# Transpose of the squared-ReLU activations in both MLPs moved from TensorE and PSUM to VectorE 32x32 block transposes in SBUF, with new semaphores, new transpose-use counts and a later load of the layer-norm bias row

A Trainium2 kernel in raw Bass, reviewed for correctness before it was run.

## The reference

~~~python
import math
import jax, jax.numpy as jnp
from jax import lax
import numpy as np
D_MODEL = 2048
BATCH = 1
SEQ = 256
DEPTH = 2
CHUNK = 64
N_MIXERS = 2
N_ATTN_LAYERS = (DEPTH + 1) // 2
N_SGU_LAYERS = DEPTH // 2
HEAD_DIM = 64
N_HEADS = D_MODEL // HEAD_DIM
N_KV_HEADS = 4
GROUP = N_HEADS // N_KV_HEADS
Q_WIDTH = N_HEADS * HEAD_DIM
KV_WIDTH = N_KV_HEADS * HEAD_DIM
QKV_WIDTH = Q_WIDTH + 2 * KV_WIDTH
WINDOW = 128
WINDOW_CHUNKS = WINDOW // CHUNK
BAND = WINDOW_CHUNKS * CHUNK
ROT_DIM = HEAD_DIM // 4
ROPE_THETA = 500000.0
NEG_INF = -1e30
SGU_BLOCK = 128
SGU_WIDTH = D_MODEL
SGU_GROUPS = 8
SGU_GROUP_DIM = SGU_WIDTH // SGU_GROUPS
D_FF = 4 * D_MODEL
NORM_EPS = 1e-6
POS_OFFSET_MAX = 65536
kernel_name = "hybrid_swa_sink_gmlp_trunk"
def rms_norm(x, g):
    xf = x.astype(jnp.float32)
    y = xf * lax.rsqrt(jnp.mean(xf * xf, axis=-1, keepdims=True) + NORM_EPS)
    return (y * g.astype(jnp.float32)).astype(x.dtype)
def partial_rotary(t, cos, sin):
    half = ROT_DIM // 2
    tr = t[..., :ROT_DIM].astype(jnp.float32)
    t1, t2 = tr[..., :half], tr[..., half:]
    rot = jnp.concatenate([t1 * cos - t2 * sin, t2 * cos + t1 * sin], axis=-1)
    return jnp.concatenate([rot.astype(t.dtype), t[..., ROT_DIM:]], axis=-1)
def chunk_band(t):
    parts = []
    for s in range(WINDOW_CHUNKS - 1, -1, -1):
        if s == 0:
            parts.append(t)
        else:
            pad = [(0, 0), (s, 0)] + [(0, 0)] * (t.ndim - 2)
            parts.append(jnp.pad(t[:, :-s], pad))
    return jnp.concatenate(parts, axis=2)
def sliding_window_sink_attention(h, positions, w_qkv, w_o, sinks):
    B, S, _ = h.shape
    n_chunks = S // CHUNK
    qkv = h @ w_qkv
    q = qkv[..., :Q_WIDTH].reshape(B, S, N_HEADS, HEAD_DIM)
    k = qkv[..., Q_WIDTH:Q_WIDTH + KV_WIDTH].reshape(B, S, N_KV_HEADS, HEAD_DIM)
    v = qkv[..., Q_WIDTH + KV_WIDTH:].reshape(B, S, N_KV_HEADS, HEAD_DIM)
    inv_freq = ROPE_THETA ** (-jnp.arange(0, ROT_DIM, 2, dtype=jnp.float32) / ROT_DIM)
    ang = positions.astype(jnp.float32)[..., None] * inv_freq
    cos = jnp.cos(ang)[:, :, None, :]
    sin = jnp.sin(ang)[:, :, None, :]
    q = partial_rotary(q, cos, sin)
    k = partial_rotary(k, cos, sin)
    q = q.reshape(B, n_chunks, CHUNK, N_KV_HEADS, GROUP, HEAD_DIM).astype(jnp.float32)
    kb = chunk_band(k.reshape(B, n_chunks, CHUNK, N_KV_HEADS, HEAD_DIM)).astype(jnp.float32)
    vb = chunk_band(v.reshape(B, n_chunks, CHUNK, N_KV_HEADS, HEAD_DIM)).astype(jnp.float32)
    shift_j = (WINDOW_CHUNKS - 1) - jnp.arange(BAND) // CHUNK
    valid = jnp.arange(n_chunks)[:, None] >= shift_j[None, :]
    scale = 1.0 / math.sqrt(HEAD_DIM)
    scores = jnp.einsum('bcqkgd,bcjkd->bckgqj', q, kb) * scale
    scores = jnp.where(valid[None, :, None, None, None, :], scores, NEG_INF)
    sink = sinks.astype(jnp.float32).reshape(1, 1, N_KV_HEADS, GROUP, 1, 1)
    m = jnp.maximum(jnp.max(scores, axis=-1, keepdims=True), sink)
    p = jnp.exp(scores - m)
    probs = p / (jnp.sum(p, axis=-1, keepdims=True) + jnp.exp(sink - m))
    o = jnp.einsum('bckgqj,bcjkd->bcqkgd', probs, vb)
    o = o.reshape(B, S, Q_WIDTH).astype(h.dtype)
    return o @ w_o
def chunked_spatial_gating(h, w_in, ln_g, ln_b, w_s, b_s):
    B, S, _ = h.shape
    z = jax.nn.gelu(h @ w_in)
    u, v = z[..., :SGU_WIDTH], z[..., SGU_WIDTH:]
    vf = v.astype(jnp.float32)
    mu = jnp.mean(vf, axis=-1, keepdims=True)
    var = jnp.mean(jnp.square(vf - mu), axis=-1, keepdims=True)
    vn = (vf - mu) * lax.rsqrt(var + NORM_EPS) * ln_g.astype(jnp.float32) + ln_b.astype(jnp.float32)
    vn = vn.reshape(B, S // SGU_BLOCK, SGU_BLOCK, SGU_GROUPS, SGU_GROUP_DIM)
    cidx = jnp.arange(SGU_BLOCK) // CHUNK
    mask = cidx[None, :] <= cidx[:, None]
    ws = jnp.where(mask[None], w_s.astype(jnp.float32), 0.0)
    sv = jnp.einsum('gij,bnjgc->bnigc', ws, vn) + b_s.astype(jnp.float32).T[:, :, None]
    gated = u.astype(jnp.float32) * sv.reshape(B, S, SGU_WIDTH)
    return gated.astype(h.dtype) @ w_out_placeholder_guard(w_s, gated) if False else None
def w_out_placeholder_guard(a, b):
    return a
def sgu_mixer(h, w_in, ln_g, ln_b, w_s, b_s, w_out):
    B, S, _ = h.shape
    z = jax.nn.gelu(h @ w_in)
    u, v = z[..., :SGU_WIDTH], z[..., SGU_WIDTH:]
    vf = v.astype(jnp.float32)
    mu = jnp.mean(vf, axis=-1, keepdims=True)
    var = jnp.mean(jnp.square(vf - mu), axis=-1, keepdims=True)
    vn = (vf - mu) * lax.rsqrt(var + NORM_EPS) * ln_g.astype(jnp.float32) + ln_b.astype(jnp.float32)
    vn = vn.reshape(B, S // SGU_BLOCK, SGU_BLOCK, SGU_GROUPS, SGU_GROUP_DIM)
    cidx = jnp.arange(SGU_BLOCK) // CHUNK
    mask = cidx[None, :] <= cidx[:, None]
    ws = jnp.where(mask[None], w_s.astype(jnp.float32), 0.0)
    sv = jnp.einsum('gij,bnjgc->bnigc', ws, vn) + b_s.astype(jnp.float32).T[:, :, None]
    gated = u.astype(jnp.float32) * sv.reshape(B, S, SGU_WIDTH)
    return gated.astype(h.dtype) @ w_out
def squared_relu_mlp(h, w_up, w_down):
    return jnp.square(jax.nn.relu(h @ w_up)) @ w_down
def setup_inputs(seed: int = 0) -> dict:
    key = jax.random.key(seed)
    ks = jax.random.split(key, 16)
    f32 = jnp.float32
    x = jax.random.normal(ks[0], (BATCH, SEQ, D_MODEL), f32)
    offsets = jax.random.randint(ks[1], (BATCH, 1), 0, POS_OFFSET_MAX, dtype=jnp.int32)
    positions = offsets + jnp.arange(SEQ, dtype=jnp.int32)[None, :]
    norm_gains = 1.0 + 0.05 * jax.random.normal(ks[2], (DEPTH, 4, D_MODEL), f32)
    attn_w_qkv = jax.random.normal(ks[3], (N_ATTN_LAYERS, D_MODEL, QKV_WIDTH), f32) * D_MODEL ** -0.5
    attn_w_o = jax.random.normal(ks[4], (N_ATTN_LAYERS, Q_WIDTH, D_MODEL), f32) * Q_WIDTH ** -0.5
    attn_sinks = jax.random.normal(ks[5], (N_ATTN_LAYERS, N_HEADS), f32)
    sgu_w_in = jax.random.normal(ks[6], (N_SGU_LAYERS, D_MODEL, 2 * SGU_WIDTH), f32) * D_MODEL ** -0.5
    sgu_ln_g = 1.0 + 0.05 * jax.random.normal(ks[7], (N_SGU_LAYERS, SGU_WIDTH), f32)
    sgu_ln_b = 0.02 * jax.random.normal(ks[8], (N_SGU_LAYERS, SGU_WIDTH), f32)
    sgu_w_s = jax.random.normal(ks[9], (N_SGU_LAYERS, SGU_GROUPS, SGU_BLOCK, SGU_BLOCK), f32) * SGU_BLOCK ** -0.5
    sgu_b_s = 0.1 * jax.random.normal(ks[10], (N_SGU_LAYERS, SGU_GROUPS, SGU_BLOCK), f32)
    sgu_w_out = jax.random.normal(ks[11], (N_SGU_LAYERS, SGU_WIDTH, D_MODEL), f32) * SGU_WIDTH ** -0.5
    mlp_w_up = jax.random.normal(ks[12], (DEPTH, D_MODEL, D_FF), f32) * D_MODEL ** -0.5
    mlp_w_down = jax.random.normal(ks[13], (DEPTH, D_FF, D_MODEL), f32) * D_FF ** -0.5
    return {"x": x, "positions": positions, "norm_gains": norm_gains,
            "attn_w_qkv": attn_w_qkv, "attn_w_o": attn_w_o, "attn_sinks": attn_sinks,
            "sgu_w_in": sgu_w_in, "sgu_ln_g": sgu_ln_g, "sgu_ln_b": sgu_ln_b,
            "sgu_w_s": sgu_w_s, "sgu_b_s": sgu_b_s, "sgu_w_out": sgu_w_out,
            "mlp_w_up": mlp_w_up, "mlp_w_down": mlp_w_down}
def reference(x, positions, norm_gains, attn_w_qkv, attn_w_o, attn_sinks,
              sgu_w_in, sgu_ln_g, sgu_ln_b, sgu_w_s, sgu_b_s, sgu_w_out,
              mlp_w_up, mlp_w_down):
    h = x
    for i in range(DEPTH):
        g = norm_gains[i]
        j = i // N_MIXERS
        a = rms_norm(h, g[0])
        if i % N_MIXERS == 0:
            a = sliding_window_sink_attention(a, positions, attn_w_qkv[j], attn_w_o[j], attn_sinks[j])
        else:
            a = sgu_mixer(a, sgu_w_in[j], sgu_ln_g[j], sgu_ln_b[j], sgu_w_s[j], sgu_b_s[j], sgu_w_out[j])
        h = h + rms_norm(a, g[1])
        c = squared_relu_mlp(rms_norm(h, g[2]), mlp_w_up[i], mlp_w_down[i])
        h = h + rms_norm(c, g[3])
    return h
_drawn_inputs = setup_inputs
def setup_inputs(seed=0):
    import zlib
    import numpy as np
    out = dict(_drawn_inputs(seed))
    spreads = {}
    factors = {'attn_sinks': 6.809, 'sgu_ln_b': 5.769}
    for name, (base, spread) in spreads.items():
        noise = np.random.default_rng([zlib.crc32(name.encode()), seed]).standard_normal(out[name].shape)
        drawn = base * np.exp(spread * noise) if base else spread * noise
        out[name] = __import__('jax').numpy.asarray(drawn.astype(out[name].dtype))
    for name, factor in factors.items():
        out[name] = (out[name] * factor).astype(out[name].dtype)
    return out
~~~

## The kernel before

This version passed the check below.

Parts that the change does not touch are left out, as marked.

~~~python
import math
from contextlib import ExitStack, contextmanager
import numpy as np
import concourse.bass as bass
from concourse import mybir
F32 = mybir.dt.float32
F32R = mybir.dt.float32r
I32 = mybir.dt.int32
ALU = mybir.AluOpType
ACT = mybir.ActivationFunctionType
AX_X = mybir.AxisListType.X
P = 128
SEQ = 256
TOK = SEQ // P
D = 2048
KB = D // P
COL = 512
NB = D // COL
SLAB_KB = 2
SLAB = SLAB_KB * COL
RAW_SLOTS = 4
SLOTS = 8
LEAD = 3
PAIRS = KB // SLAB_KB // 2
QUARTERS = 4
HEADS, HD, KVH = 32, 64, 4
GROUP = HEADS // KVH
PAIRED = GROUP // 2
CHUNK = 64
ROT = HD // 4
HALF = ROT // 2
THETA = 500000.0
SG = 8
SGD = D // SG
EPS = 1e-6
SCALE = 1.0 / math.sqrt(HD)
UNIT = [(0, 0), (1, 0), (2, 0), (0, 1), (1, 1), (2, 1), (3, 0), (3, 1)]
UNITS = len(UNIT)
B_KV, B_Q, B_WO = 0, 1, 5
B_MLP0 = B_WO + NB
B_V = B_MLP0 + 2 * NB * QUARTERS
B_U, B_OUT = B_V + NB, B_V + 2 * NB
B_MLP1 = B_V + 3 * NB
BLOCKS = B_MLP1 + 2 * NB * QUARTERS
T_MLP0 = 2 * UNITS
T_V = T_MLP0 + 2 * NB * QUARTERS
T_U = T_V + UNITS
T_MLP1 = T_U + 2 * NB + UNITS
TWO_PI = 2 * math.pi
PI_1 = 6.28125
PI_2 = float(np.float32(math.floor((TWO_PI - PI_1) * 2.0 ** 19) / 2.0 ** 19))
PI_3 = float(np.float32(TWO_PI - PI_1 - PI_2))
ROUNDER = 1.5 * 2.0 ** 23
PI_MAX = float(np.nextafter(np.float32(math.pi), np.float32(0)))
class Chain:
    def __init__(self, eng, sem):
        self.eng, self.sem, self.n = eng, sem, 0
    def link(self, ins):
        self.n = self.n + 1
        ins.then_inc(self.sem, 1)
        self.eng.wait_ge(self.sem, self.n)
# ... lines 62 to 68 left out
def trunk(nc, x, positions, gains, w_qkv, w_o, sinks, w_in, ln_g, ln_b, w_s, b_s, w_out, w_up, w_down, out):
    ctx = ExitStack()
    with ctx:
        def sb(name, shape, dt=F32):
            return ctx.enter_context(nc.sbuf_tensor(name, shape, dt))
        def bank(name):
            return ctx.enter_context(nc.psum_tensor(name, [P, COL], F32))
        def sem(name):
            return ctx.enter_context(nc.semaphore(name))
# ... lines 78 to 117 left out
        p_sum = sb("p_sum", [P, 2, PAIRED])
        den = sb("den", [P, 2, PAIRED])
        r_den = sb("r_den", [P, 2, PAIRED])
        stats = sb("stats", [P, TOK, NB, 6])
        moments = sb("moments", [P, TOK, 2])
        yf = y[:, :, :].rearrange("p t n -> p (t n)")
        k_sb = yf[:, 0:1024].rearrange("p (t n) -> p t n", t=TOK)
        kT = yf[:, 1024:2048].rearrange("p (g n) -> p g n", g=KVH)
        qT = yf[:, 2048:3072].rearrange("p (c h n) -> p c h n", c=4, h=PAIRED)
        k_cur = yf[:, 3072:3072 + SEQ]
        probs = [buf[:, 0:1024].rearrange("p (b n) -> p b n", b=2) for buf in (work, gain)]
        pT = work[:, 1024:2048].rearrange("p (b n) -> p b n", b=2)
        v_band = work[:, 2048:2816].rearrange("p (v n) -> p v n", v=3)
        v_cur = work[:, 2816:3008].rearrange("p (v n) -> p v n", v=3)
        ws_raw = s[:, :, :].rearrange("p t (g n) -> p (t g) n", n=P)
        lnb = work[:, 0:D]
        wsT = work[:, D:D + SG * P].rearrange("p (g n) -> p g n", g=SG)
        acc = [bank("acc0"), bank("acc1")]
        tb = [bank("t0"), bank("t1")]
        scores = ctx.enter_context(nc.psum_tensor("scores", [P, 2, COL], F32))
        sc = [scores[:, 0, :], scores[:, 1, :]]
        ob = [bank("o0"), bank("o1")]
        junk = ob[1]
        x_landed = [sem(f"x_landed{i}") for i in range(UNITS)]
        gains_landed = sem("gains_landed")
        pos_landed = sem("pos_landed")
        sinks_landed = sem("sinks_landed")
        ws_landed = sem("ws_landed")
        row_landed = [sem(f"row_landed{i}") for i in range(6)]
        slab_landed = [sem(f"slab_landed{i}") for i in range(RAW_SLOTS)]
        out_stored = sem("out_stored")
        consts_made = sem("consts_made")
        zeros_made = sem("zeros_made")
        pos_cast = sem("pos_cast")
        pos_filled = sem("pos_filled")
        hi_made = sem("hi_made")
        lo_made = sem("lo_made")
        slab_used = sem("slab_used")
        half_done = sem("half_done")
        acc_free = sem("acc_free")
        t_filled = sem("t_filled")
        t_hi = sem("t_hi")
        t_lo = sem("t_lo")
        h_ready = sem("h_ready")
        squared = sem("squared")
        y_squared = sem("y_squared")
        y_scaled = sem("y_scaled")
        norm_sum = sem("norm_sum")
        norm_mean = sem("norm_mean")
        norm_root = sem("norm_root")
        norm_done = sem("norm_done")
        small_filled = sem("small_filled")
        small_copied = sem("small_copied")
        angles_made = sem("angles_made")
        sincos_made = sem("sincos_made")
        qkv_evac = sem("qkv_evac")
        rotated = sem("rotated")
        kt_filled = sem("kt_filled")
        kt_copied = sem("kt_copied")
        qt_filled = sem("qt_filled")
        qt_copied_act = sem("qt_copied_act")
# ... lines 179 to 190 left out
        normed = sem("normed")
        gates_made = sem("gates_made")
        gates_ready = sem("gates_ready")
        gated = sem("gated")
        out_ready = sem("out_ready")
        dve_chain = sem("dve_chain")
        block = ctx.enter_context(nc.Block())
        def at_least(eng, sem_, value):
            if not isinstance(value, int) or value > 0:
                eng.wait_ge(sem_, value)
        def product_done(eng, blk, t):
            if t == 0:
                eng.wait_ge(half_done, blk + 1)
            else:
                eng.wait_ge(slab_used, (blk + 1) * (2 * PAIRS))
        def keys(c):
            return (CHUNK, 0) if c == 0 else (2 * CHUNK, (c - 1) * CHUNK)
        def slab_ahead(blk, i):
            i = i + 2 * LEAD
            return (blk, i) if i < 2 * PAIRS else (blk + 1, i - 2 * PAIRS)
        @block.sync
        def _(sp):
            def load_x(n):
                pair, t = UNIT[n]
                f = slice(pair * COL, (pair + 1) * COL)
                sp.dma_start(h[:, t, f], x[0].rearrange("(t p) n -> p t n", p=P)[:, t, f]).then_inc(x_landed[n], 16)
            def load_block(blk, w, col, kb0=0, slabs=range(2 * PAIRS)):
                rows = w.rearrange("(k p) n -> p k n", p=P)
                for i in slabs:
                    at_least(sp, lo_made, blk * (2 * PAIRS) + (i + 1 - RAW_SLOTS))
                    src = rows[:, bass.ds(kb0 + i * SLAB_KB, SLAB_KB), bass.ds(col, COL)]
                    sp.dma_start(w_raw[:, i % RAW_SLOTS, :].rearrange("p (k n) -> p k n", k=SLAB_KB), src
                                 ).then_inc(slab_landed[i % RAW_SLOTS], 16)
            def load_mlp(base, layer):
                for q0, q1 in ((0, 1), (1, QUARTERS)):
                    with sp.Fori(q0, q1) as q:
                        with sp.Fori(0, NB) as j:
# ... lines 228 to 246 left out
            for n in range(UNITS):
                t, c = n // NB, n % NB
                f = slice(c * COL, (c + 1) * COL)
                sp.wait_ge(out_ready, n + 1)
                sp.dma_start(out[0, t * P:(t + 1) * P, f], h[:, t, f]).then_inc(out_stored, 16)
            sp.wait_ge(out_stored, 16 * UNITS)
        @block.gpsimd
        def _(pool):
            nc.gpsimd.memset(ident[:, :], 0.0).then_inc(consts_made, 1)
            pool.wait_ge(consts_made, 1)
            nc.gpsimd.affine_select(out=ident[:, :], in_=ident[:, :], compare_op=ALU.not_equal, fill=1.0,
                                    base=0, pattern=[[-1, P]], channel_multiplier=1).then_inc(consts_made, 1)
            for i in range(HALF):
                f = float(np.float32(THETA) ** np.float32(-2.0 * i / ROT))
                nc.gpsimd.memset(freq[:, i:i + 1], f).then_inc(consts_made, 1)
            def load_row(n, dst, row):
                pool.dma_start(dst, row.partition_broadcast(P)).then_inc(row_landed[n], 16)
            pool.wait_ge(pt_filled, 2 * KVH)
            load_row(0, gain[:, :], gains[0, 1])
            pool.dma_start(bs_rows[:, :], b_s[0]).then_inc(ws_landed, 16)
            pool.wait_ge(y_scaled, 2 * NB)
            load_row(1, gain[:, :], gains[0, 3])
            load_row(3, lnb, ln_b[0])
            nc.gpsimd.memset(wsT[CHUNK:P, :, 0:CHUNK], 0.0).then_inc(ws_masked, 1)
            pool.wait_ge(y_scaled, 4 * NB)
            pool.wait_ge(h_ready, 2 * UNITS)
            load_row(2, gain[:, :], ln_g[0])
            pool.dma_start(ws_raw, w_s[0].rearrange("g i j -> i g j")).then_inc(ws_landed, 16)
            pool.wait_ge(normed, 2 * NB)
            load_row(4, gain[:, :], gains[1, 1])
            pool.wait_ge(y_scaled, 6 * NB)
            load_row(5, gain[:, :], gains[1, 3])
        @block.tensor
        def _(pe):
            def multiply_slab(blk, x_hi, x_lo, i, t, bank=acc):
                if i == 0 and not (isinstance(blk, int) and blk <= B_Q):
                    pe.wait_ge(acc_free, blk * 2 + (t - 1))
                if t == 0:
                    pe.wait_ge(lo_made, blk * (2 * PAIRS) + (i + 1))
                for k in range(SLAB_KB):
                    kb = i * SLAB_KB + k
                    tok = slice(t * P, (t + 1) * P)
                    col = slice(k * COL, (k + 1) * COL)
                    w1, w2 = w_hi[:, i % SLOTS, col], w_lo[:, i % SLOTS, col]
                    nc.tensor.matmul(bank[t][:, :], lhsT=x_hi[:, kb, tok], rhs=w1, start=(kb == 0), stop=False)
# ... lines 292 to 296 left out
                elif i == 2 * PAIRS - 1:
                    last.then_inc(half_done, 1)
            def multiply(blk, x_hi, x_lo, pair, t, between=None):
                multiply_slab(blk, x_hi, x_lo, 2 * pair, t)
                if between:
                    between()
                multiply_slab(blk, x_hi, x_lo, 2 * pair + 1, t)
            def transpose_s(t, use, ready, count):
                pe.wait_ge(ready, count)
                at_least(pe, t_lo, (use - 1) * 4)
# ... lines 307 to 309 left out
            def transpose_unit(n, use0, first_layer=False):
# ... lines 311 to 319 left out
                last.then_inc(t_filled, 1)
            def last_block(blk, use0=None):
                for pair in (0, 1):
                    for t in range(TOK):
# ... lines 324 to 335 left out
            def first_block(blk, use0, first_layer=False):
# ... lines 337 to 345 left out
                for step, (t, i) in enumerate(order):
                    pe.wait_ge(t_lo, (use0 + UNIT.index((i // 2, t))) * 4 + (i % 2 + 1) * SLAB_KB)
                    multiply_slab(blk, a_hi, a_lo, i, t, sc if first_layer else acc)
                    if step in units:
                        transpose_unit(units[step], use0, first_layer)
                h_base[0] += 0 if first_layer else UNITS
            h_base = [0]
            def plain_block(blk, x_hi, x_lo, hooks=None, between=None):
                for pair in range(PAIRS):
                    for half in range(TOK):
# ... lines 356 to 399 left out
            def attend(blk, g, x_hi, x_lo, in_o=False):
                transpose_q(g, 0)
                steps = {
                    (0, 0): [lambda: transpose_q(g, 1), lambda: score(g, 0)],
                    (1, 0): [lambda: score(g, 1)],
                    (1, 1): [lambda: transpose_p(g, 0)],
                    (2, 0): [lambda: weigh_v(g, 0)],
                    (2, 1): [lambda: transpose_p(g, 1)],
                    (3, 0): [lambda: weigh_v(g, 1)],
                }
                between = {}
                if in_o:
                    steps[2, 1] += [lambda: pe.wait_ge(o_lo, 2 * KVH - 1)]
                    between[3, 0] = lambda: weigh_v(g, 1)
                    steps[3, 0] = [lambda: pe.wait_ge(o_lo, 2 * KVH)]
                plain_block(blk, x_hi, x_lo, steps, between)
            def mlp(base, layer, use0, then):
                def up_to_b(q, j, t):
                    use = q * (2 * NB) + j * 2 + (use0 + UNITS + t)
                    transpose_s(t, use, squared, q * (2 * NB) + j * 2 + (2 * NB * QUARTERS * layer + t + 1))
                def both(q, j):
                    return {(0, 0): [lambda: up_to_b(q, j, 0)], (0, 1): [lambda: up_to_b(q, j, 1)]}
                def quarter(q, blk, first, then=None, last=False):
                    if first:
                        first_block(blk, use0)
                    else:
                        plain_block(blk, a_hi, a_lo)
                    with pe.Fori(1, NB) as j:
                        plain_block(blk + j, a_hi, a_lo, both(q, j - 1))
                    down(q, blk + NB, 0, both(q, NB - 1))
                    with pe.Fori(1, NB - 1 if last else NB) as j:
                        down(q, blk + (NB + j), j, None)
                    if last:
                        last_block(blk + 2 * NB - 1, then)
                def down(q, blk, j, hooks):
                    for pair in range(PAIRS):
                        if hooks and pair == PAIRS - 1:
                            pe.wait_ge(t_lo, q * (8 * NB) + 4 * (use0 + UNITS + 2 * NB))
                        for half in range(TOK):
                            multiply(blk, b_hi, b_lo, pair, half)
                            for step in (hooks or {}).get((pair, half), ()):
                                step()
                quarter(0, base, True)
                with pe.Fori(1, QUARTERS - 1) as q:
                    quarter(q, q * (2 * NB) + base, False)
                quarter(QUARTERS - 1, base + (QUARTERS - 1) * 2 * NB, False, then, True)
            pe.wait_ge(zeros_made, 1)
            idle_products(5)
            pe.wait_ge(consts_made, 2)
            pe.wait_ge(gains_landed, 16)
            nc.tensor.transpose(ob[0][:, 0:P], gain_rows[:, :], ident[:, :]).then_inc(small_filled, 1)
            first_block(B_KV, 0, first_layer=True)
            def transpose_k(t):
                pe.wait_ge(rotated, 1)
                for g in range(KVH):
                    last = nc.tensor.transpose(tb[t][:, g * P:(g + 1) * P], k_sb[:, t, g * P:(g + 1) * P],
                                               ident[:, :])
                last.then_inc(kt_filled, 1)
            plain_block(B_Q, a_hi, a_lo, {(1, 0): [lambda: transpose_k(0)], (1, 1): [lambda: transpose_k(1)]})
            pe.wait_ge(kt_copied, 2)
            with pe.Fori(0, KVH - 1) as g:
                attend(g + (B_Q + 1), g, a_hi, a_lo)
            pe.wait_ge(o_lo, 2 * (KVH - 1))
            attend(B_WO, KVH - 1, b_hi, b_lo, in_o=True)
# ... lines 464 to 498 left out
            def gated_ready():
                pe.wait_ge(t_lo, 4 * (T_U + 2 * NB))
            plain_block(B_OUT, b_hi, b_lo, {(0, 0): [lambda: u_to_b(NB - 1, 0)],
                                            (0, 1): [lambda: u_to_b(NB - 1, 1)],
# ... lines 503 to 508 left out
        def _(act):
            def split_slab(blk, i):
                act.wait_ge(slab_landed[i % RAW_SLOTS],
                            blk * (32 * PAIRS // RAW_SLOTS) + 16 * (i // RAW_SLOTS + 1))
                at_least(act, slab_used, blk * (2 * PAIRS) + (i + 1 - SLOTS))
                nc.scalar.activation(w_hi[:, i % SLOTS, :], w_raw[:, i % RAW_SLOTS, :], ACT.Copy).then_inc(hi_made, 1)
            def split_slabs(blk, pair):
                for i in (2 * pair, 2 * pair + 1):
                    split_slab(blk, i)
            def split_next(blk, *slabs):
                for i in slabs:
                    if not (isinstance(blk, int) and blk == BLOCKS - 1 and i + 2 * LEAD >= 2 * PAIRS):
# ... lines 521 to 523 left out
            def split_unit(n, use0, norm):
# ... lines 525 to 530 left out
                last.then_inc(t_hi, 1)
            def split_s(t, use, kb0):
                act.wait_ge(t_filled, use + 1)
                nc.scalar.activation(b_hi[:, bass.ds(kb0, 4), t * P:(t + 1) * P],
                                     tb[t][:, :].rearrange("p (k n) -> p k n", k=4), ACT.Copy).then_inc(t_hi, 1)
            def take_root(tok=slice(0, TOK)):
                norms[0] += 1
                act.wait_ge(norm_mean, norms[0])
                nc.scalar.activation(root[:, tok], mean_sq[:, tok], ACT.Sqrt).then_inc(norm_root, 1)
            norms = [0]
            def square_h(t, part):
                f = slice(part * D // 2, (part + 1) * D // 2)
                nc.scalar.activation(b_hi[:, 8 * part + 4 * t:8 * part + 4 * t + 4, :].rearrange("p k n -> p (k n)"),
                                     h[:, t, f], ACT.Square, accum_out=pre_ssq[:, part, t:t + 1]).then_inc(norm_sum, 1)
            def first_block(blk, use0, norm, evac, layer0=False):
                h0 = h_seen[0]
                h_seen[0] += 0 if layer0 else UNITS
                def square(t, part):
                    if layer0:
                        for pair in (2 * part, 2 * part + 1):
                            act.wait_ge(x_landed[UNIT.index((pair, t))], 16)
                    else:
                        act.wait_ge(h_ready, h0 + UNIT.index((2 * part + 1, t)) + 1)
                    square_h(t, part)
                if layer0:
# ... lines 556 to 588 left out
            h_seen = [0]
            def read_out(blk, t, dst, func):
                product_done(act, blk, t)
                return nc.scalar.activation(dst, acc[t][:, :], func, scale=r_in[:, t:t + 1])
            def square_y(blk, j, t, n):
                act.wait_ge(acc_free, blk * 2 + (t + 1))
                at_least(act, y_squared, j * TOK + (n + t))
                nc.scalar.activation(junk[:, :], y[:, t, bass.ds(j * COL, COL)], ACT.Square,
                                     accum_out=ssq[:, t, bass.ds(j, 1)]).then_inc(y_squared, 1)
            def product_to_y(base, j, n=None):
                for pair in range(PAIRS):
                    split_ahead(base + j, pair)
                if n is not None:
                    for t in range(TOK):
                        square_y(base + j, j, t, n)
            def last_block(blk, n, then=None):
                for pair in range(PAIRS - 1):
                    split_ahead(blk, pair)
                square_y(blk, NB - 1, 0, n)
                take_root(slice(0, 1))
                if then:
                    split_unit(0, *then)
                    split_unit(1, *then)
                square_y(blk, NB - 1, 1, n)
                take_root(slice(1, 2))
            def mlp(base, layer, use0, n, then):
                def up_tile(blk, t):
                    read_out(blk, t, s[:, t, :], ACT.Relu).then_inc(acc_free, 1)
                    act.wait_ge(acc_free, blk * 2 + (t + 1))
                    nc.scalar.activation(s[:, t, :], s[:, t, :], ACT.Square).then_inc(squared, 1)
                def up_evac(blk):
                    for t in range(TOK):
                        up_tile(blk, t)
                def up_splits(q, j):
                    for t in range(TOK):
                        split_s(t, q * (2 * NB) + j * 2 + (use0 + UNITS + t), j * 4)
                def quarter(q, blk, first, last):
                    if first:
                        first_block(blk, use0, 4 * layer + 2, lambda t: up_tile(blk, t))
                    else:
                        for pair in range(PAIRS):
                            split_ahead(blk, pair)
                        up_evac(blk)
                    with act.Fori(1, NB) as j:
                        split_ahead(blk + j, 0)
                        up_splits(q, j - 1)
                        for pair in range(1, PAIRS):
                            split_ahead(blk + j, pair)
                        up_evac(blk + j)
                    split_ahead(blk + NB, 0)
                    up_splits(q, NB - 1)
                    for pair in range(1, PAIRS):
                        split_ahead(blk + NB, pair)
                    if last:
                        for t in range(TOK):
                            square_y(blk + NB, 0, t, n)
                    if last:
                        with act.Fori(1, NB - 1) as j:
                            product_to_y(blk + NB, j, n)
                        last_block(blk + 2 * NB - 1, n, then)
                    else:
                        with act.Fori(1, NB) as j:
                            product_to_y(blk + NB, j)
                quarter(0, base, True, False)
                with act.Fori(1, QUARTERS - 1) as q:
                    quarter(q, q * (2 * NB) + base, False, False)
                quarter(QUARTERS - 1, base + (QUARTERS - 1) * 2 * NB, False, True)
            act.dma_start(gain_rows[:, :], gains.rearrange("l i (k p) -> (l i k) p", p=P)).then_inc(gains_landed, 16)
            act.dma_start(pos_i[:, :], positions[0].rearrange("(t p) -> t p", p=P)).then_inc(pos_landed, 16)
            act.wait_ge(consts_made, 2)
            nc.scalar.activation(warm[:, :], ident[:, 0:1], ACT.Sqrt)
            act.wait_ge(small_filled, 1)
            nc.scalar.activation(gain_cols[:, :], ob[0][:, 0:P], ACT.Copy).then_inc(small_copied, 1)
            act.wait_ge(small_copied, 1)
            def kv_evac(t):
# ... lines 664 to 673 left out
            def q_evac(blk, t):
                read_out(blk, t, s[:, t, :], ACT.Copy).then_inc(acc_free, 1)
            split_ahead(B_Q, 0)
            split_ahead(B_Q, 1)
# ... lines 678 to 741 left out
            def v_tile(j, t):
                read_out(j + B_V, t, y[:, t, bass.ds(j * COL, COL)], ACT.Gelu_apprx_tanh).then_inc(acc_free, 1)
            def v_evac(j):
                for t in range(TOK):
# ... lines 746 to 757 left out
            for i in range(2):
                full = sc[i][:, :].rearrange("p (g n) -> p g n", g=4)
                nc.scalar.activation(wsT[0:CHUNK, 4 * i:4 * i + 4, :], full[0:CHUNK], ACT.Copy)
                nc.scalar.activation(wsT[CHUNK:P, 4 * i:4 * i + 4, CHUNK:P], full[CHUNK:P, :, CHUNK:P],
                                     ACT.Copy).then_inc(small_copied, 1)
            act.wait_ge(small_filled, 3)
            nc.scalar.activation(bs_cols[:, :], ob[0][:, 0:SG], ACT.Copy).then_inc(small_copied, 1)
            for pair in range(1, PAIRS):
                split_ahead(B_U, pair)
# ... lines 767 to 787 left out
        def _(dve):
# ... lines 789 to 791 left out
            def split_slab(blk, i):
                dve.wait_ge(hi_made, blk * (2 * PAIRS) + (i + 1))
                nc.vector.tensor_tensor(w_lo[:, i % SLOTS, :], w_raw[:, i % RAW_SLOTS, :],
                                        w_hi[:, i % SLOTS, :].bitcast(F32), ALU.subtract).then_inc(lo_made, 1)
            def split_slabs(blk, pair):
                for i in (2 * pair, 2 * pair + 1):
                    split_slab(blk, i)
            def split_next(blk, *slabs):
                for i in slabs:
                    if not (isinstance(blk, int) and blk == BLOCKS - 1 and i + 2 * LEAD >= 2 * PAIRS):
                        split_slab(*slab_ahead(blk, i))
            def split_ahead(blk, pair):
                split_next(blk, 2 * pair, 2 * pair + 1)
            def split_unit(n, use0, norm):
                pair, t = UNIT[n]
                dve.wait_ge(t_hi, use0 + n + 1)
                for k in range(4):
                    kb = 4 * pair + k
                    tok = slice(t * P, (t + 1) * P)
                    nc.vector.scalar_tensor_tensor(
                        out=a_lo[:, kb, tok], in0=tb[n % 2][:, k * P:(k + 1) * P],
                        scalar=gain_cols[:, norm * KB + kb:norm * KB + kb + 1],
                        in1=a_hi[:, kb, tok].bitcast(F32), op0=ALU.mult, op1=ALU.subtract).then_inc(t_lo, 1)
            def split_s(t, use, kb0):
                dve.wait_ge(t_hi, use + 1)
                at = (slice(None), bass.ds(kb0, 4), slice(t * P, (t + 1) * P))
                nc.vector.tensor_tensor(b_lo[at], tb[t][:, :].rearrange("p (k n) -> p k n", k=4),
                                        b_hi[at].bitcast(F32), ALU.subtract).then_inc(t_lo, 4)
            def update_h(n, done=h_ready):
                pair, t = UNIT[n]
                f = slice(pair * COL, (pair + 1) * COL)
                last = pair == NB - 1
                nc.vector.scalar_tensor_tensor(out=h[:, t, f], in0=s[:, t, :] if last else y[:, t, f],
                                               scalar=r_out[:, t:t + 1],
                                               in1=h[:, t, f], op0=ALU.mult, op1=ALU.add).then_inc(done, 1)
            def mean(tok=slice(0, TOK)):
                norms[0] += 1
                nc.vector.tensor_scalar(mean_sq[:, tok], sum_sq[:, tok], 1.0 / D, EPS, ALU.mult, ALU.add
                                        ).then_inc(norm_mean, 1)
            def inverse(dst, tok=slice(0, TOK)):
                dve.wait_ge(norm_root, norms[0])
                nc.vector.reciprocal(dst[:, tok], root[:, tok]).then_inc(norm_done, 1)
            def first_block(blk, use0, norm, layer0=False):
                def update(n):
# ... lines 836 to 873 left out
            def tile_to_y(blk, j, add, t):
                dst = y[:, t, bass.ds(j * COL, COL)]
                product_done(dve, blk, t)
                if add:
                    nc.vector.tensor_tensor(dst, acc[t][:, :], dst, ALU.add).then_inc(acc_free, 1)
                else:
                    nc.vector.tensor_copy(dst, acc[t][:, :]).then_inc(acc_free, 1)
            def to_y(blk, j, add):
                for t in range(TOK):
                    tile_to_y(blk, j, add, t)
            def scale_y(j, t, n):
                dst = y[:, t, bass.ds(j * COL, COL)]
                dve.wait_ge(y_squared, j * TOK + (n + t + 1))
                nc.vector.tensor_tensor(dst, dst, gain[:, bass.ds(j * COL, COL)], ALU.mult).then_inc(y_scaled, 1)
            def scale_to_s(blk, t):
                dve.wait_ge(acc_free, 2 * blk + t + 1)
                nc.vector.tensor_tensor(s[:, t, :], y[:, t, D - COL:D], gain[:, D - COL:D], ALU.mult
                                        ).then_inc(y_scaled, 1)
            def product_to_y(blk0, j, add, n=None):
                for pair in range(PAIRS):
                    split_ahead(blk0 + j, pair)
                to_y(blk0 + j, j, add)
                if n is not None:
                    for t in range(TOK):
                        scale_y(j, t, n)
            def finish_y(blk0, add, n, then=None):
                with dve.Fori(1, NB - 1) as j:
                    product_to_y(blk0, j, add, n)
# ... lines 902 to 904 left out
                for t in range(TOK):
# ... lines 906 to 908 left out
                    tile_to_y(blk, NB - 1, add, t)
                    if not (t == 1 and then):
                        scale_to_s(blk, t)
                    else:
                        split_unit(1, *then)
                    dve.wait_ge(y_squared, n + 2 * (NB - 1) + t + 1)
                    link(nc.vector.tensor_reduce(sum_sq[:, tok], ssq[:, t, :], AX_X, ALU.add))
                    mean(tok)
                    if t == 1 and then:
                        scale_to_s(blk, t)
                    inverse(r_out, tok)
                    dve.wait_ge(norm_done, norms[0])
                    dve.wait_ge(y_scaled, n + 2 * (NB - 1) + t + 1)
                    for unit in range(3 * t, 3 * t + (3 if t == 0 or not then else 1)):
                        update_h(unit, h_ready if then else out_ready)
                    if not then:
                        update_h(UNIT.index((NB - 1, t)), out_ready)
            def mlp(base, layer, use0, n, then):
                def up_splits(q, j):
                    for t in range(TOK):
                        split_s(t, q * (2 * NB) + j * 2 + (use0 + UNITS + t), j * 4)
                def quarter(q, blk, first, last):
                    if first:
                        first_block(blk, use0, 4 * layer + 2)
                    else:
                        for pair in range(PAIRS):
                            split_ahead(blk, pair)
                    with dve.Fori(1, NB) as j:
                        split_ahead(blk + j, 0)
                        up_splits(q, j - 1)
                        for pair in range(1, PAIRS):
                            split_ahead(blk + j, pair)
                    split_ahead(blk + NB, 0)
                    up_splits(q, NB - 1)
                    for pair in range(1, PAIRS):
                        split_ahead(blk + NB, pair)
                    to_y(blk + NB, 0, not first)
                    if last:
                        for t in range(TOK):
                            scale_y(0, t, n)
                        finish_y(blk + NB, True, n, then)
                    else:
                        with dve.Fori(1, NB) as j:
                            product_to_y(blk + NB, j, not first)
                quarter(0, base, True, False)
                with dve.Fori(1, QUARTERS - 1) as q:
                    quarter(q, q * (2 * NB) + base, False, False)
                dve.wait_ge(row_landed[1 if layer == 0 else 5], 16)
                quarter(QUARTERS - 1, base + (QUARTERS - 1) * 2 * NB, False, True)
            def rotary_angles():
                dve.wait_ge(consts_made, 2 + HALF)
                for t in range(TOK):
                    last = nc.vector.tensor_scalar(ang[:, t, :], freq[:, :], pos_f[:, t:t + 1], None, ALU.mult)
                link(last)
                for i in range(2):
# ... lines 964 to 974 left out
                nc.vector.tensor_scalar(red[:, :, :, :], red[:, :, :, :], PI_MAX, -PI_MAX, ALU.min, ALU.max
                                        ).then_inc(angles_made, 1)
            nc.vector.memset(b_hi[:, 0:2, :].bitcast(F32), 0.0).then_inc(zeros_made, 1)
            dve.wait_ge(pos_landed, 16)
            nc.vector.tensor_copy(pos_rows[:, :], pos_i[:, :]).then_inc(pos_cast, 1)
# ... lines 980 to 983 left out
            def rotate(x, tiles, heads):
# ... lines 985 to 992 left out
                nc.vector.tensor_tensor(t1, part[0], part[1], ALU.subtract)
                nc.vector.tensor_tensor(t2, part[2], part[3], ALU.add).then_inc(rotated, 1)
            dve.wait_ge(sincos_made, 1)
            dve.wait_ge(qkv_evac, 2)
# ... lines 997 to 1015 left out
            def copy_cur(g):
                nc.vector.tensor_copy(k_cur, kT[:, bass.ds(g, 1), :].rearrange("p g n -> p (g n)"))
                nc.vector.tensor_copy(v_cur, v_band[:, :, bass.ds(g * HD, HD)]).then_inc(cur_copied, 1)
            def copy_qT(g):
                dve.wait_ge(qt_filled, g * 2 + 2)
# ... lines 1021 to 1053 left out
            LINKS = 2 * 4 + TOK
# ... lines 1055 to 1083 left out
            def v_stats(j):
                for t in range(TOK):
                    dve.wait_ge(acc_free, j * 2 + (2 * B_V + t + 1))
                    nc.vector.bn_stats(stats[:, t, bass.ds(j, 1), :].rearrange("p a n -> p (a n)"),
                                       y[:, t, bass.ds(j * COL, COL)]).then_inc(dve_chain, 1)
                    chain.n = chain.n + 1
            v_stats(0)
# ... lines 1091 to 1098 left out
            norms[0] += 1
            nc.vector.tensor_scalar(mean_sq[:, :], moments[:, :, 1], EPS, None, ALU.add).then_inc(norm_mean, 1)
            split_ahead(B_U, 0)
            inverse(r_out)
# ... lines 1103 to 1105 left out
            def layer_norm(c):
# ... lines 1107 to 1111 left out
                for t in range(TOK):
                    nc.vector.scalar_tensor_tensor(out=y[:, t, f], in0=y[:, t, f], scalar=r_out[:, t:t + 1],
                                                   in1=lnb[:, f], op0=ALU.mult, op1=ALU.add).then_inc(normed, 1)
            def gates_to_y(c):
                for t in range(TOK):
# ... lines 1117 to 1153 left out
INS = ("x", "positions", "norm_gains", "attn_w_qkv", "attn_w_o", "attn_sinks", "sgu_w_in", "sgu_ln_g", "sgu_ln_b",
       "sgu_w_s", "sgu_b_s", "sgu_w_out", "mlp_w_up", "mlp_w_down")
def kernel(**inputs):
# ... lines 1157 to 1160 left out
    for name in INS:
        a = np.ascontiguousarray(inputs[name])
        arrays[f"in_{name}"] = a
        args.append(nc.dram_tensor(f"in_{name}", a.shape, mybir.dt.from_np(a.dtype), kind="ExternalInput").ap())
    out = nc.dram_tensor("out_0", arrays["in_x"].shape, F32, kind="ExternalOutput").ap()
# ... lines 1166 to 1169 left out
~~~

## The change

The change takes the per-column-block transposes of `s` off TensorE, so that its stream in the MLP is almost pure matmul. VectorE turns `s` into a scratch view `sT` of `work` with 32x32 block transposes, interleaved with the weight-slab splits. ScalarE then rounds `sT` into `b_hi`, VectorE subtracts to get `b_lo`, and TensorE waits on `b_ready` pair by pair in the first down block. Because `sT` shares memory with `lnb`, the load of `ln_b` moves to after MLP 0.

~~~diff
--- before.py
+++ after.py
@@ -42,9 +42,9 @@
 B_U, B_OUT = B_V + NB, B_V + 2 * NB
 B_MLP1 = B_V + 3 * NB
 BLOCKS = B_MLP1 + 2 * NB * QUARTERS
 T_MLP0 = 2 * UNITS
-T_V = T_MLP0 + 2 * NB * QUARTERS
+T_V = T_MLP0
 T_U = T_V + UNITS
 T_MLP1 = T_U + 2 * NB + UNITS
 TWO_PI = 2 * math.pi
 PI_1 = 6.28125
@@ -129,8 +129,9 @@
         pT = work[:, 1024:2048].rearrange("p (b n) -> p b n", b=2)
         v_band = work[:, 2048:2816].rearrange("p (v n) -> p v n", v=3)
         v_cur = work[:, 2816:3008].rearrange("p (v n) -> p v n", v=3)
         ws_raw = s[:, :, :].rearrange("p t (g n) -> p (t g) n", n=P)
+        sT = work[:, 0:4 * SEQ].rearrange("p (k n) -> p k n", k=4)
         lnb = work[:, 0:D]
         wsT = work[:, D:D + SG * P].rearrange("p (g n) -> p g n", g=SG)
         acc = [bank("acc0"), bank("acc1")]
         tb = [bank("t0"), bank("t1")]
@@ -159,8 +160,11 @@
         t_hi = sem("t_hi")
         t_lo = sem("t_lo")
         h_ready = sem("h_ready")
         squared = sem("squared")
+        s_turned = sem("s_turned")
+        b_hi_made = sem("b_hi_made")
+        b_ready = sem("b_ready")
         y_squared = sem("y_squared")
         y_scaled = sem("y_scaled")
         norm_sum = sem("norm_sum")
         norm_mean = sem("norm_mean")
@@ -202,8 +206,10 @@
             if t == 0:
                 eng.wait_ge(half_done, blk + 1)
             else:
                 eng.wait_ge(slab_used, (blk + 1) * (2 * PAIRS))
+        def up_index(layer, q, j):
+            return (layer * QUARTERS + q) * NB + j
         def keys(c):
             return (CHUNK, 0) if c == 0 else (2 * CHUNK, (c - 1) * CHUNK)
         def slab_ahead(blk, i):
             i = i + 2 * LEAD
@@ -265,13 +271,13 @@
             load_row(0, gain[:, :], gains[0, 1])
             pool.dma_start(bs_rows[:, :], b_s[0]).then_inc(ws_landed, 16)
             pool.wait_ge(y_scaled, 2 * NB)
             load_row(1, gain[:, :], gains[0, 3])
-            load_row(3, lnb, ln_b[0])
             nc.gpsimd.memset(wsT[CHUNK:P, :, 0:CHUNK], 0.0).then_inc(ws_masked, 1)
             pool.wait_ge(y_scaled, 4 * NB)
             pool.wait_ge(h_ready, 2 * UNITS)
             load_row(2, gain[:, :], ln_g[0])
+            load_row(3, lnb, ln_b[0])
             pool.dma_start(ws_raw, w_s[0].rearrange("g i j -> i g j")).then_inc(ws_landed, 16)
             pool.wait_ge(normed, 2 * NB)
             load_row(4, gain[:, :], gains[1, 1])
             pool.wait_ge(y_scaled, 6 * NB)
@@ -413,33 +419,25 @@
                     between[3, 0] = lambda: weigh_v(g, 1)
                     steps[3, 0] = [lambda: pe.wait_ge(o_lo, 2 * KVH)]
                 plain_block(blk, x_hi, x_lo, steps, between)
             def mlp(base, layer, use0, then):
-                def up_to_b(q, j, t):
-                    use = q * (2 * NB) + j * 2 + (use0 + UNITS + t)
-                    transpose_s(t, use, squared, q * (2 * NB) + j * 2 + (2 * NB * QUARTERS * layer + t + 1))
-                def both(q, j):
-                    return {(0, 0): [lambda: up_to_b(q, j, 0)], (0, 1): [lambda: up_to_b(q, j, 1)]}
                 def quarter(q, blk, first, then=None, last=False):
                     if first:
                         first_block(blk, use0)
                     else:
                         plain_block(blk, a_hi, a_lo)
                     with pe.Fori(1, NB) as j:
-                        plain_block(blk + j, a_hi, a_lo, both(q, j - 1))
-                    down(q, blk + NB, 0, both(q, NB - 1))
+                        plain_block(blk + j, a_hi, a_lo)
+                    first_down(q, blk + NB)
                     with pe.Fori(1, NB - 1 if last else NB) as j:
-                        down(q, blk + (NB + j), j, None)
+                        plain_block(blk + (NB + j), b_hi, b_lo)
                     if last:
                         last_block(blk + 2 * NB - 1, then)
-                def down(q, blk, j, hooks):
+                def first_down(q, blk):
                     for pair in range(PAIRS):
-                        if hooks and pair == PAIRS - 1:
-                            pe.wait_ge(t_lo, q * (8 * NB) + 4 * (use0 + UNITS + 2 * NB))
+                        pe.wait_ge(b_ready, up_index(layer, q, pair + 1))
                         for half in range(TOK):
                             multiply(blk, b_hi, b_lo, pair, half)
-                            for step in (hooks or {}).get((pair, half), ()):
-                                step()
                 quarter(0, base, True)
                 with pe.Fori(1, QUARTERS - 1) as q:
                     quarter(q, q * (2 * NB) + base, False)
                 quarter(QUARTERS - 1, base + (QUARTERS - 1) * 2 * NB, False, then, True)
@@ -618,11 +616,11 @@
                     nc.scalar.activation(s[:, t, :], s[:, t, :], ACT.Square).then_inc(squared, 1)
                 def up_evac(blk):
                     for t in range(TOK):
                         up_tile(blk, t)
-                def up_splits(q, j):
-                    for t in range(TOK):
-                        split_s(t, q * (2 * NB) + j * 2 + (use0 + UNITS + t), j * 4)
+                def s_to_b(q, j):
+                    act.wait_ge(s_turned, up_index(layer, q, j + 1))
+                    nc.scalar.activation(b_hi[:, bass.ds(j * 4, 4), :], sT, ACT.Copy).then_inc(b_hi_made, 1)
                 def quarter(q, blk, first, last):
                     if first:
                         first_block(blk, use0, 4 * layer + 2, lambda t: up_tile(blk, t))
                     else:
@@ -630,16 +628,18 @@
                             split_ahead(blk, pair)
                         up_evac(blk)
                     with act.Fori(1, NB) as j:
                         split_ahead(blk + j, 0)
-                        up_splits(q, j - 1)
-                        for pair in range(1, PAIRS):
-                            split_ahead(blk + j, pair)
+                        split_ahead(blk + j, 1)
+                        s_to_b(q, j - 1)
+                        split_ahead(blk + j, 2)
+                        split_ahead(blk + j, 3)
                         up_evac(blk + j)
                     split_ahead(blk + NB, 0)
-                    up_splits(q, NB - 1)
-                    for pair in range(1, PAIRS):
-                        split_ahead(blk + NB, pair)
+                    split_ahead(blk + NB, 1)
+                    s_to_b(q, NB - 1)
+                    split_ahead(blk + NB, 2)
+                    split_ahead(blk + NB, 3)
                     if last:
                         for t in range(TOK):
                             square_y(blk + NB, 0, t, n)
                     if last:
@@ -816,8 +816,15 @@
                 dve.wait_ge(t_hi, use + 1)
                 at = (slice(None), bass.ds(kb0, 4), slice(t * P, (t + 1) * P))
                 nc.vector.tensor_tensor(b_lo[at], tb[t][:, :].rearrange("p (k n) -> p k n", k=4),
                                         b_hi[at].bitcast(F32), ALU.subtract).then_inc(t_lo, 4)
+            def turn_s(dst):
+                for src in range(4):
+                    part = s[src * 32:src * 32 + 32, :, :].rearrange("p t (k n) -> p k t n", n=P)
+                    turned = sT[dst * 32:dst * 32 + 32, :, :].rearrange("p k (t n) -> p k t n", n=P)
+                    last = nc.vector.transpose(turned[:, :, :, src * 32:src * 32 + 32],
+                                               part[:, :, :, dst * 32:dst * 32 + 32])
+                return last
             def update_h(n, done=h_ready):
                 pair, t = UNIT[n]
                 f = slice(pair * COL, (pair + 1) * COL)
                 last = pair == NB - 1
@@ -923,26 +930,33 @@
                         update_h(unit, h_ready if then else out_ready)
                     if not then:
                         update_h(UNIT.index((NB - 1, t)), out_ready)
             def mlp(base, layer, use0, n, then):
-                def up_splits(q, j):
-                    for t in range(TOK):
-                        split_s(t, q * (2 * NB) + j * 2 + (use0 + UNITS + t), j * 4)
+                def s_to_b(q, j, blk):
+                    for slab in range(4):
+                        if slab == 0:
+                            dve.wait_ge(squared, up_index(layer, q, j + 1) * TOK)
+                            dve.wait_ge(lo_made, blk * (2 * PAIRS) + 4)
+                        last = turn_s(slab)
+                        if slab == 3:
+                            last.then_inc(s_turned, 1)
+                        split_next(blk, slab)
+                    dve.wait_ge(b_hi_made, up_index(layer, q, j + 1))
+                    at = (slice(None), bass.ds(j * 4, 4))
+                    nc.vector.tensor_tensor(b_lo[at], sT, b_hi[at].bitcast(F32), ALU.subtract).then_inc(b_ready, 1)
                 def quarter(q, blk, first, last):
                     if first:
                         first_block(blk, use0, 4 * layer + 2)
                     else:
                         for pair in range(PAIRS):
                             split_ahead(blk, pair)
                     with dve.Fori(1, NB) as j:
-                        split_ahead(blk + j, 0)
-                        up_splits(q, j - 1)
-                        for pair in range(1, PAIRS):
-                            split_ahead(blk + j, pair)
-                    split_ahead(blk + NB, 0)
-                    up_splits(q, NB - 1)
-                    for pair in range(1, PAIRS):
-                        split_ahead(blk + NB, pair)
+                        s_to_b(q, j - 1, blk + j)
+                        split_ahead(blk + j, 2)
+                        split_ahead(blk + j, 3)
+                    s_to_b(q, NB - 1, blk + NB)
+                    split_ahead(blk + NB, 2)
+                    split_ahead(blk + NB, 3)
                     to_y(blk + NB, 0, not first)
                     if last:
                         for t in range(TOK):
                             scale_y(0, t, n)
~~~

## The check

The check is the build for the chip, then a run in the instruction-level simulator with its race detector on. The run must end, and the outputs must be finite and agree with the reference within bounds. The ways it can end:

A. it passes
B. a data race: two accesses to the same memory (SBUF, PSUM or DRAM) that nothing orders, a PSUM bank conflict among them
C. a semaphore race: a wait that different increments can meet, or an increment or clear that is not ordered with a wait and can change what the wait sees
D. deadlock or hang: instructions wait on each other for ever, whether the build finds the cycle, the simulator stops, or the run times out
E. NaN or inf turns up in an output or on the way
F. wrong values: finite, but they differ from the reference by more than the check allows
G. a read of memory that was never written or still holds another tile's data, or an access out of bounds
H. the build refuses the kernel: no space, an operand or instruction that the hardware rules do not allow, or a check of the builder such as low-precision accumulation
I. the chip stops the program with an error

## The review, before the run

**Transpose layout (least trust).** `turn_s(dst)` reads `s[src*32:+32]` viewed as `[32, k=4, t=2, 32]` and writes `sT[dst*32:+32]` with the same shape. If each 32x32 block is turned on its own, `sT[dst*32+n, k, t*128+src*32+p] = s[src*32+p, t, k*128+dst*32+n]`. That is feature on partitions, k block, then token, which is the layout of `b_hi[:, kb, tok]`. The 16 transposes cover all 128 partitions and 1024 columns, so nothing is left unwritten. What the code cannot settle is whether the builder takes fp32, three free dims, and input and output in different quadrants. The starts are multiples of 32 and the shapes match. The Trainium skill's VectorE page describes independent 32x32 blocks into SBUF, which fits.

**`s`.** ScalarE writes it in `up_tile`. VectorE reads it after `squared >= up_index(j+1)*TOK`, and two increments per block match. ScalarE's next overwrite, `up_evac(blk + j)`, follows its own `act.wait_ge(s_turned, ...)`. The last block of a quarter is covered by `s_to_b(q, NB - 1)`. Safe.

**`sT`.**
- ScalarE reads after `s_turned`, which is attached to the last of the 16 transposes.
- VectorE's subtract waits for `b_hi_made`, which follows `s_turned`, so the same-engine read after write is closed.
- The next `turn_s` must follow that subtract. `dve.wait_ge(lo_made, blk*8 + 4)` closes this, because slabs (blk,2) and (blk,3) are split after the previous subtract. The wait on itself cannot block, since slabs through (blk,5) were already split when block blk begins.

**`work` aliases.** `probs` ends with attention, before `squared` can rise. `lnb` is now loaded after `y_scaled >= 4*NB` and `h_ready >= 2*UNITS`. Both are raised by VectorE after its last MLP 0 subtract, which had already observed ScalarE's read through `b_hi_made`. In MLP 1 the layer norm's VectorE reads of `lnb` are long past. `wsT` starts at column 2048 and `sT` ends at 1024.

**`b_hi`, `b_lo`.** The previous quarter's down products are finished before the first `up_evac` of the next quarter passes `product_done`. In `first_down`, pair p reads k blocks 4p to 4p+3, which are column block j=p, behind `b_ready >= up_index(layer, q, pair + 1)`. ScalarE may write blocks 12 to 15 meanwhile, which are disjoint. Later down blocks inherit the wait.

**Counts.** `up_index` gives 1..16 for layer 0 and 17..32 for layer 1. `s_turned`, `b_hi_made` and `b_ready` rise once per column block, each from one engine. The PSUM transpose count loses 32 uses: `T_V` becomes 16, which is first-block uses 0..7 plus MLP 0 uses 8..15. `T_U` and `T_MLP1` follow by definition. Bank parity stays even, and the prefetched unit 0 waits `t_lo >= 60`, which the 64 increments reach.

**Deadlock.** In block b, ScalarE first rounds slabs (b,6), (b,7), (b+1,0), (b+1,1). These need `slab_used` up to 8b+2 and loads gated on `lo_made` up to 8b+6, all reachable without the transposed data. VectorE needs only the first three of these before `s_turned`. ScalarE then copies, VectorE subtracts, and both finish the remaining splits. In `first_down`, pair 0 needs only j=0, which was made in an earlier block, so slabs 0 and 1 are freed and pair 3 gets its operand. Eight splits per block still occur on each engine.

**Other checks.** The subtract's two SBUF inputs both start at partition 0, so the different-quadrant hang does not arise. The dtypes into `b_hi` and `b_lo` are as before, and the transpose moves values unchanged. PSUM use only shrinks. Int-plus-register expressions already occur, as in `blk + (NB + j)`. `b_lo[at]` is indexed with two of three dims, but partial indexing is used already, as in `full[0:CHUNK]`.

Chances: A 0.86, B 0.03, C 0.01, D 0.02, E 0.005, F 0.025, G 0.005, H 0.04, I 0.005.

Forecast: A

## The result

The version passed the check. It also gave the right result on a Trainium2 chip.

## An earlier try

An earlier version of this change failed with a data race:

~~~text
RaceCondition: Single-core race (core 0)
WRITE(work) without proper synchronization with prior op READ(work) which is DVE instruction #374, but this WRITE is only synchronized with DVE instructions through #373.
Prior Instruction I-9797 : DVE TensorTensor out=[dt.float32r@b_lo_set:R[DVE_tmp_9808][[4096, 128], [1, 1024]]] in=[dt.float32@work_set:[[3072, 128], [1, 1024]], dt.float32@b_hi_set:R[DVE_tmp_9806][[4096, 128], [1, 1024]]] op=AluOpType.subtract  update:S[b_ready]++1
Current Instruction I-9756 : DVE StreamTranspose wait:S[squared]>=R[DVE_tmp_9753] out=[dt.float32@work_set:[[3072, 32], [128, 8], [1, 32]]] in=[dt.float32@s_set:[[1024, 32], [128, 4], [512, 2], [1, 32]]] 
~~~

From that version to this one:

~~~diff
--- before.py
+++ after.py
@@ -929,18 +929,19 @@
                     for unit in range(3 * t, 3 * t + (3 if t == 0 or not then else 1)):
                         update_h(unit, h_ready if then else out_ready)
                     if not then:
                         update_h(UNIT.index((NB - 1, t)), out_ready)
             def mlp(base, layer, use0, n, then):
                 def s_to_b(q, j, blk):
                     for slab in range(4):
                         if slab == 0:
                             dve.wait_ge(squared, up_index(layer, q, j + 1) * TOK)
+                            dve.wait_ge(lo_made, blk * (2 * PAIRS) + 4)
                         last = turn_s(slab)
                         if slab == 3:
                             last.then_inc(s_turned, 1)
                         split_next(blk, slab)
                     dve.wait_ge(b_hi_made, up_index(layer, q, j + 1))
                     at = (slice(None), bass.ds(j * 4, 4))
                     nc.vector.tensor_tensor(b_lo[at], sT, b_hi[at].bitcast(F32), ALU.subtract).then_inc(b_ready, 1)
                 def quarter(q, blk, first, last):
                     if first:
~~~

## Which parts matter

Each of these was run through the same check:

- the change without its part at lines 417 to 441 (from `def up_to_b(q, j, t):`) of the kernel before: deadlocked ("DeadlockException: Deadlock detected! / simulate(): machine quiescent with 43 timeline(s) still parked — deadlock: /   core 0 I-10026: parked on SemWait { wait: SyncWait { sync_type: semaphore, id: 127, ant_name: Some("hi_made"), wait_mode: sem_ge_reg, wait_value: None, wait_reg: Some("DVE_tmp_10023") }, receive_overhead_ns: 7 }")
- the change without its part at lines 820 to 944 (from `def update_h(n, done=h_ready):`) of the kernel before: deadlocked ("DeadlockException: Deadlock detected! / simulate(): machine quiescent with 5 timeline(s) still parked — deadlock: /   core 0 I-11614: parked on SemWait { wait: SyncWait { sync_type: semaphore, id: 128, ant_name: Some("lo_made"), wait_mode: sem_ge_reg, wait_value: None, wait_reg: Some("SP_tmp_262") }, receive_overhead_ns: 0 }")

## Why

**Reuse of `sT` (decided by the earlier try).** The last reader of `sT` in a trip is VectorE's own subtract into `b_lo`. The next writer is the next trip's `turn_s(0)`, on the same engine.

Without the added wait, the detector reported that the transpose was "only synchronized with DVE instructions through #373", while the subtract was #374. The counts explain that gap of one instruction. The previous trip runs `split_next(blk, slab)` for slabs 0 to 3, then the subtract, then `split_ahead` for pairs 2 and 3.

Seen from the next block `blk`, the last split before the subtract brings `lo_made` to `blk*8 + 2`, and the four after it bring it to `blk*8 + 6`. The sync engine's load of slab 5 waits for exactly `blk*8 + 2`, and VectorE observes that load through `hi_made`. Existing waits therefore ordered the split just before the subtract, but not the subtract.

`dve.wait_ge(lo_made, blk * (2 * PAIRS) + 4)` names an increment two splits after the subtract. By count `+ 3` would also reach past it and `+ 2` would not (neither was run). The wait cannot block for ever, because the splits that raise it stand earlier in VectorE's program.

**`sT` from write to read.** `s_turned` is on the last of 16 transposes, and ScalarE waits for it before its copy into `b_hi`. VectorE waits for `b_hi_made` before its subtract, so its read after its own write also crosses a semaphore.

**`s`.** VectorE waits for `squared` at two per column block. ScalarE's next `up_evac` stands after its own wait on `s_turned`.

**TensorE must change with the others (run).** With the old TensorE part kept, the run deadlocks. The old hook waits `at_least(pe, t_lo, (use - 1) * 4)`. With `T_MLP0` = 16, use 18 needs `t_lo` at 68. Two first blocks of eight units give 64, and nothing in the new MLP raises it further before its last down block.

By count, TensorE stops after pair 0, half 0 of some block b, with `slab_used` at 8b. ScalarE's split of slab (b+1, 0), standing before its `s_to_b`, needs 8b+1. VectorE then waits for that slab's `hi_made`. The printed VectorE waiter on `hi_made` fits this; the upstream steps are derived.

**VectorE must change with the others (run).** With its old part kept, VectorE reaches `split_s` after one pair of splits and waits for `t_hi` at 17, where 16 is reached. ScalarE waits in `s_to_b` for an `s_turned` that nobody raises. No further `lo_made` comes, so the sync engine parks on it, as printed.

**`first_down`.** Each pair waits only for its own column block: `pe.wait_ge(b_ready, up_index(layer, q, pair + 1))`. In code order ScalarE splits four slabs before `s_to_b`, and the third and fourth need slabs 0 and 1 of this block to be used. Pair 0 needs only j = 0, made in an earlier block, so it frees them. A single wait for all four at the head would close a cycle (not run).

**`lnb` and counts.** `lnb` covers columns 0 to 2047 of `work` and `sT` covers 0 to 1023. The load now follows `y_scaled` at 16, raised after MLP 0's last subtract. `T_V = T_MLP0` drops the 32 uses that no longer happen. Neither old form was run alone.

**Layout and legality.** The pass settles that the builder takes the fp32 transposes across quadrants and that the values agree with the reference within the check's bounds.

**Not settled.** Whether the earlier race would have corrupted anything on the chip is not shown, and neither is the gain in speed.

## On a chip

The Trainium skill's VectorE page reports stale same-engine reads on trn2 when no semaphore stands between two consecutive VectorE instructions; here the `sT` read after write and its reuse both cross semaphores in the code. The chip run gave the right result, but nothing shown says how many runs were made or with which inputs.

## The review in hindsight

The forecast was right. The deciding step was the third `sT` bullet: "`dve.wait_ge(lo_made, blk*8 + 4)` closes this, because slabs (blk,2) and (blk,3) are split after the previous subtract." The earlier try failed exactly there, with that line as the only difference, so the review found both the hazard and its guard by counting. Its deadlock paragraph also holds: pair 0 of `first_down` needs only j = 0 and so frees slabs 0 and 1.

One real weakness is the ranking. The review gave the transpose layout the least trust, while the thinnest ordering was the reuse of `sT`: the waits already present reached `blk*8 + 2`, one instruction short. Counting how far they reached would have shown that everything there hangs on the one new line.

## What to carry to other kernels

When a scratch buffer is written and last read by the same engine in a loop, look for an explicit drain between the two, or for a wait on an increment attached to the last read or to a later compute instruction of that engine; program order did not satisfy the race detector here. Count which instruction each existing wait really reaches, since ordering can stop one instruction short. When a handoff moves from one engine to another, check that every engine drops the old counts together, because leaving one on the old protocol deadlocked in both runs.
